# A change to a kernel

A Trainium2 kernel in raw Bass. Each change is traced through the code before it is run; then its result is given, and at the end why.

## The inputs

From the reference program:

~~~python
D_MODEL = 1024
BATCH = 1
SEQ = 512
DEPTH = 1
MEM_LEN = 256
EPS = 1e-6
SSD_INNER = 2 * D_MODEL
SSD_HEAD_DIM = 64
SSD_HEADS = SSD_INNER // SSD_HEAD_DIM
SSD_GROUPS = 4
SSD_HPG = SSD_HEADS // SSD_GROUPS
SSD_STATE = 128
SSD_CONV = 5
SSD_CHUNK = 128
SSD_XBC = SSD_INNER + 2 * SSD_GROUPS * SSD_STATE
ATTN_HEAD_DIM = 64
ATTN_Q_HEADS = D_MODEL // ATTN_HEAD_DIM
ATTN_KV_HEADS = 4
ATTN_GQA = ATTN_Q_HEADS // ATTN_KV_HEADS
ATTN_WIDTH = ATTN_Q_HEADS * ATTN_HEAD_DIM
ATTN_KV_WIDTH = ATTN_KV_HEADS * ATTN_HEAD_DIM
ATTN_WINDOW = 128
ATTN_BLOCK = 128
ROPE_THETA = 10000.0
XATTN_HEADS = 4
XATTN_HEAD_DIM = D_MODEL // XATTN_HEADS
FFN_HIDDEN = ((8 * D_MODEL + 3 * 256 - 1) // (3 * 256)) * 256
IN_SPLITS = (SSD_INNER, SSD_XBC, SSD_HEADS, SSD_HEADS, ATTN_WIDTH, ATTN_KV_WIDTH, ATTN_KV_WIDTH, 2 * D_MODEL)
IN_WIDTH = SSD_INNER + SSD_XBC + 2 * SSD_HEADS + ATTN_WIDTH + 2 * ATTN_KV_WIDTH + 2 * D_MODEL
D_MIX = D_MODEL
HGRN_W = D_MIX // 2
HGRN_HEADS = 4
def setup_inputs(seed=0):
    out = dict(first_inputs(seed))
    for name, value in second_inputs(seed + 1).items():
        if name != "x":
            out[name + "_2"] = value
    return out
def setup_inputs(seed=0):
    import zlib
    import numpy as np
    out = dict(_drawn_inputs(seed))
    spreads = {}
    factors = {'ssd_norm_g': 4.028,
     'attn_sink': 8.0,
     'norm_xattn_g': 8.0,
     'norm_mem_g': 8.0,
     'norm_ffn_g': 2.973,
     'ffn1_norm_2': 5.291,
     'mix_norm_2': 2.78,
     'lb_param_2': 8.0,
     'hgrn_out_norm_2': 8.0,
     'xattn_norm_2': 8.0,
     'mem_norm_2': 8.0,
     'ffn2_norm_2': 22.592,
     'final_norm_2': 8.077}
    for name, (base, spread) in spreads.items():
        noise = np.random.default_rng([zlib.crc32(name.encode()), seed]).standard_normal(out[name].shape)
        drawn = base * np.exp(spread * noise) if base else spread * noise
        out[name] = __import__('jax').numpy.asarray(drawn.astype(out[name].dtype))
    for name, factor in factors.items():
        out[name] = (out[name] * factor).astype(out[name].dtype)
    return out
~~~

## The kernel

This version passes the check below. Parts that the changes do not touch are left out, as marked.

~~~python
from contextlib import ExitStack
import concourse.bass as bass
from concourse import mybir
F32 = mybir.dt.float32
F32R = mybir.dt.float32r
I32 = mybir.dt.int32
ACT = mybir.ActivationFunctionType
ALU = mybir.AluOpType
AX = mybir.AxisListType
P = 128
S = 512
BASE = 17408
EPS = 1e-6
# ... lines 14 to 22 left out
class Counts:
    def __init__(self, make):
        self.make, self.sems, self.count, self.when, self.latest, self.full = make, {}, {}, {}, {}, False
    def up(self, engine, name, events, by):
        if name not in self.sems:
            self.sems[name] = self.make("s_" + name)
        self.count[name] = self.count.get(name, 0) + by
        for event in events:
            self.when[event] = (self.sems[name], self.count[name])
        if by == 1:
            self.latest[engine] = (self.sems[name], self.count[name])
        return self.sems[name], by
    def at(self, *event):
        if event not in self.when:
            assert not self.full, event
            return NONE
        return self.when[event]
    def mark(self, engine, label):
# ... lines 41 to 46 left out
    def wait_ge(self, sem, n):
        if n and self.seen.get(id(sem), 0) < n:
            self.seen[id(sem)] = n
            self.engine.wait_ge(sem, n)
# ... lines 51 to 59 left out
    def new(self, *key):
        self.use[key] = self.n
        self.n += 1
# ... lines 63 to 65 left out
def build(nc, io, scr):
    with ExitStack() as ctx:
# ... lines 68 to 72 left out
        at = T.at
# ... lines 74 to 88 left out
        acc = at_kb(114, [P, S], name="acc")
# ... lines 90 to 148 left out
        qb_, ke, kN = (at_kb(192 + 2 * i, [P, S], name="hw") for i in range(3))
        state = [None] + [at_kb(198 + 0.5 * i, [P, P], name="state") for i in range(3)]
        lvl = at_kb(199.5, [P, 7, P], name="lvl")
        osq = at_kb(203, [P, S], name="osq")
# ... lines 153 to 155 left out
        main, side = Ring(bank[0:4]), Ring(bank[4:8])
        tmp = Ring([at_kb(106 + i * 2, [P, S], name="T") for i in range(4)])
        zb = Ring([at_kb(kb, [P, S], name="zb") for kb in (139, 155)])
        W = Ring([at_kb(182 + 2 * i, [P, S], name="W") for i in range(3)])
        def V(name, i=0, n=1):
            o = VEC[name] + i
            return vec[:, o:o + n]
        def free(ring, name, n):
            return at(name, "free", n - len(ring.tiles)) if n >= len(ring.tiles) else NONE
        def v4(ap):
            return ap.rearrange("p (c t) -> p c t", c=4)
        def v8(ap):
            return ap.rearrange("p (h d) -> p h d", h=8)
        def b64(ap):
            return ap.unsqueeze(2).to_broadcast([P, 8, 64])
# ... lines 171 to 180 stand in the diff
        for i in range(2):
            weights(f"q{i}", columns("w_in", i, 5184), 8, "mix")
        weights("k", [(io["w_in"], 6208, 256)], 8, "mix")
        weights("v", [(io["w_in"], 6464, 256)], 8, "mix", nat=True)
        for i in range(4):
            weights(f"xs{i}", columns("w_in", i, 2048), 8, "mix", "pool")
        weights("C", columns("w_in", 9), 8, "mix", "pool")
        weights("B", columns("w_in", 8), 8, "mix", "pool")
        weights("dt", [(io["w_in"], 5120, 64)], 8, "mix", "pool", nat=True)
        for n, c0 in (("ga", 7744), ("gs", 6720)):
            for i in range(2):
                weights(f"{n}{i}", columns("w_in", i, c0), 8, "mix")
# ... lines 193 to 202 left out
        for i in range(2):
            weights(f"xq1{i}", columns("w_xattn_q", i), 8, "xat")
        for i in range(4):
            weights(f"mkv2{i}", columns("w_kv_mem_2", i), 8, "m2", nat=i >= 2, ntok=256)
        for i in range(2):
            weights(f"xo1{i}", columns("w_xattn_out", i), 8, "xo1")
        def ffn_weights(tag, g, gc, u, uc, down):
            for i in range(11):
                weights(f"{tag}{i}", [(io[g], gc + 256 * i, 256), (io[u], uc + 256 * i, 256)], 8, tag)
            for i in range(2):
                weights(f"{tag}d{i}", columns(down, i), 22, "h" + tag)
        ffn_weights("fa", "w_ffn_in", 0, "w_ffn_in", 2816, "w_ffn_out")
        ffn_weights("fb", "ffn1_gate_2", 0, "ffn1_up_2", 0, "ffn1_down_2")
# ... lines 216 to 222 stand in the diff
            weights(f"xo2{i}", columns("w_o_mem_2", i), 8, "xo2")
        ffn_weights("fc", "ffn2_gate_2", 0, "ffn2_up_2", 0, "ffn2_down_2")
        NS = len(slots)
        X8h, X8l = [xh[:, k, :] for k in range(8)], [xl[:, k, :] for k in range(8)]
        OPERAND = {n: (X8h, X8l) for n in ("mix", "xat", "fa", "fb", "mix2", "xat2", "fc")}
# ... lines 228 to 237 left out
        def step(kind, *args):
            ORDER.append((kind, args))
# ... lines 240 to 259 left out
        def flush():
            while jobs or aged:
                pump()
            settle()
# ... lines 264 to 274 left out
        def run_beside(points):
            point()
            for g in list(beside):
                g[2] += g[1] / points
                while g[2] >= 1 and g in beside:
                    g[2] -= 1
                    if next(g[0], "end") == "end":
                        beside.remove(g)
        def start(gen, rate):
            beside.append([gen, rate, 0.0])
            return beside[-1]
        def drain(g):
            if g in beside:
# ... lines 288 to 297 stand in the diff
                    step("mm", name, j, m)
                    if i == g["ids"][-1]:
                        evict(m)
                    if m == (g["M"] - 1) // 2:
                        pump()
                    run_beside(g["M"])
                if j == 0 and late:
                    late.pop(0)()
        def square(tag, k):
            tmp.new("sq", tag, k)
            step("square", tag, k)
        def norm(tag, lag=1):
            def first():
# ... lines 311 to 319 left out
        def residual(tag, base):
            def evict(m):
                k = base + m
                step("residual", tag, k)
                if tag != "fin":
                    step("x_split", tag, k)
                    soon(1, "x_lo", tag, k)
                square(tag, k)
                if tag == "fb":
                    square("fb2", k)
            return evict
# ... lines 331 to 357 left out
        def ev_q(base):
            def evict(m):
# ... lines 360 to 409 left out
        def ev_conv(j):
            step("conv_in", j)
            def conv():
                tmp.new("ac", j)
                step("conv", j)
                def silu():
# ... lines 416 to 418 left out
                    def turn():
# ... lines 420 to 424 left out
        def ev_gate(key, base):
            def evict(m):
# ... lines 427 to 447 left out
        def ev_ba(base):
            def evict(m):
# ... lines 450 to 527 left out
        def ev_z(g):
            def evict(m):
# ... lines 530 to 537 left out
        def memory(tag, runs):
# ... lines 539 to 549 left out
            def ev(kind, i):
                def evict(m):
# ... lines 552 to 569 left out
        for _ in range(3):
# ... lines 571 to 577 left out
        def ev_bs(base):
            def evict(m):
# ... lines 580 to 588 left out
        def cross(tag, out, filler):
# ... lines 590 to 609 left out
            first = start(heads((0, 1)), 2)
            gemm(f"xq{tag}1", lambda m: step("xq_out", tag, 4 + m))
            drain(first)
            second = start(heads((2, 3)), 2 if filler else 4)
            if filler:
                memory(2, second)
                drain(second)
# ... lines 617 to 623 left out
        def ffn(tag, out):
            if tag == "fb":
                def first():
# ... lines 627 to 631 left out
                    def both():
# ... lines 633 to 635 left out
                        def scale():
# ... lines 637 to 647 left out
            for i in range(11):
                def evict(m, i=i):
# ... lines 650 to 657 left out
            for b in range(2):
                gemm(f"{tag}d{b}", residual(out, 4 * b))
# ... lines 660 to 663 left out
        step("mark", "mixer2")
        step("bounds")
        def ev_f(m):
            step("f_out", m)
            def job():
                tmp.new("f", m)
# ... lines 670 to 676 stand in the diff
            def evict(m):
                step("h_out", kind, m)
# ... lines 679 to 689 stand in the diff
            def conv():
                tmp.new("uc", m)
                step("u_conv", m)
            jobs.append(conv)
        def ev_b(m):
            tmp.new("b", m)
            step("b_out", m)
            soon(1, "b_split", m)
# ... lines 698 to 764 stand in the diff
        settle()
        for k in (0, 3, 6):
            step("fin_gain", k)
        side.new("rms", "fin")
        tmp.new("diag", "fin")
        step("rms", "fin")
        side.new("spread", "fin")
        step("mark", "Rfin")
# ... lines 773 to 778 left out
        RNS = {tag: (Rn1, 1.0 / 1024) for tag in ("xat", "fa", "fb", "xat2", "fc", "fin")}
        RNS.update({"mix": (Rn, 1.0 / 1024), "mix2": (Rn, 1.0 / 1024), "m1": (Rmn, 1.0 / 1024), "m2": (Rmn, 1.0 / 1024),
                    "h": (small[:, 20:24], 1.0 / 128)})
        RES = {"mix": (None, None, "mix"), "xat": ("bs", None, "xat"), "fa": ("heads1", None, "ffn"),
# ... lines 783 to 787 left out
        LEVEL = (64, 32, 16, 8, 4, 2, 1)
        ON_POOL = (0, 3, 6)
        ENGINES = ("pe", "act", "dve", "pool")
        def tensor(e, w):
            def up(name, *events):
                return T.up("pe", name, events, 1)
            def mm(out, l, r, start, stop, skip=False):
                return e.matmul(out, l, r, start=start, stop=stop, skip_group_check=skip)
            def weight_tile(name, j, m):
                g = G[name]
                i, n = g["ids"][j], g["n"]
                u, b = main(name, m)
                h, l = whi[i % NH], wlo[i % NH]
                xh_, xl_ = OPERAND[g["X"]]
                out = b[:, 0:n] if g["nat"] else b[:, 0:g["ntok"]]
                last = i == g["ids"][-1]
                w.wait_ge(*at("w lo", i))
# ... lines 805 to 820 stand in the diff
                    ins.then_inc(*up("gemm", ("full", name, m), ("w used", i)))
                elif last:
                    ins.then_inc(*up("gemm", ("full", name, m)))
                elif m == g["M"] - 1:
                    ins.then_inc(*up("gemm", ("w used", i)))
            def column_sums(b, sums, width):
                for c in range(width // P):
                    ins = mm(b[:, c:c + 1], sums[:, chunk(c)], ones[:, 0:1], True, True)
                return ins
            def rms(*tag):
                u, b = side("rms", *tag)
                sums, width = SUMS[tag[0]]
                w.wait_ge(*at("cst"))
                w.wait_ge(*free(side, "side", u))
                w.wait_ge(*at("sum", *tag, 7) if tag[0] != "h" else at("h sq", tag[1]))
                column_sums(b, sums, width).then_inc(*up("rms_sum", ("rms sum", *tag)))
# ... lines 837 to 839 left out
            def spread(tag):
# ... lines 841 to 845 left out
                mm(b[:, 0:width], ones, t[:, 0:width], True, True).then_inc(
# ... lines 847 to 859 left out
            def p_turn(i, j):
# ... lines 861 to 866 left out
                ins.then_inc(*up("p_turn", ("p turn", i, j)))
# ... lines 868 to 877 left out
            def turn(j):
# ... lines 879 to 884 left out
                ins.then_inc(*up("turn", ("turn", j)))
# ... lines 886 to 901 left out
            def state_(g, i):
# ... lines 903 to 907 left out
                mm(b[:], BN[:, g, chunk(c)], xw[i % 2][:], True, True).then_inc(*up("state", ("state", g, i)))
            def decay(g, c, half):
                if half == 0:
# ... lines 911 to 914 left out
                    mm(b[:, 0:P], BT[:, g, chunk(c)], CT[:, g, chunk(c)], True, True).then_inc(
# ... lines 916 to 940 left out
            def across_(g, c):
                for d, H in ((0, HF[c]), (1, HB[c])):
# ... lines 943 to 947 left out
                    mm(b[:], CT[:, g, chunk(c)], H[:], True, True).then_inc(*up("off", ("off", g, c, d)))
            def y_turn(j):
# ... lines 950 to 955 left out
                ins.then_inc(*up("y_turn", ("y turn", j)))
# ... lines 957 to 966 left out
            def x_turn(tag, h, t):
                u, b = side("xt", tag, h, t)
                w.wait_ge(*free(side, "side", u))
                w.wait_ge(*at("x scale", tag, h))
                for qb in range(4):
                    ins = e.transpose(b[:, chunk(qb)], xp[h % 2][:, qb, chunk(t)], ident)
                ins.then_inc(*up("x_turn", ("x turn", tag, h, t)))
# ... lines 974 to 982 left out
            def diagonal(h):
# ... lines 984 to 989 left out
                ins.then_inc(*up("level", ("diagonal", h)))
            def select(h, li):
                u, b = side("lv", h, li)
                n, t = W(h, li)
                w.wait_ge(*free(side, "side", u))
                w.wait_ge(*at("level k", h, li))
                w.wait_ge(*at("level q", h, li))
                for c in range(4):
                    ins = mm(b[:, chunk(c)], t[:, chunk(c)], t[:, chunk(c)], True, True)
                ins.then_inc(*up("level", ("level", h, li), ("W", "free", n)))
            def ke_turn(h):
                u, b = side("ke", h)
                w.wait_ge(*free(side, "side", u))
                w.wait_ge(*at("ke", h))
                for c in range(3):
                    ins = e.transpose(b[:, chunk(c)], ke[:, chunk(c)], ident)
                ins.then_inc(*up("h_tail", ("ke turn", h)))
            def h_states(h):
# ... lines 1008 to 1011 left out
                for c in range(3):
                    ins = mm(b[:, chunk(c)], kN[:, chunk(c)], vi[:, c, chunk(h)], True, True)
                ins.then_inc(*up("h_tail", ("h states", h)))
            def h_read(h):
                u, o = side("ho", h)
# ... lines 1017 to 1019 left out
                w.wait_ge(*at("qb", h))
                for c in range(4):
                    ins = mm(o[:, chunk(c)], vi[:, c, chunk(h)], SC[h % 2][:, c, :], True, c == 0)
# ... lines 1023 to 1029 stand in the diff
                mm(b[:], ones, osq[:], True, True).then_inc(*up("h_tail", ("h spread", h)))
            does = {"mm": weight_tile, "rms": rms, "two_rms": two_rms, "spread": spread, "scores": scores, "p_turn": p_turn,
# ... lines 1032 to 1038 stand in the diff
                elif kind in does:
                    does[kind](*args)
        def scalar(e, w):
            def up(name, *events):
                return T.up("act", name, events, 1)
            def copy(out, in_, scale=None):
                if scale is None:
                    return e.activation(out, in_, ACT.Copy)
                return e.activation(out, in_, ACT.Copy, scale=scale)
            def first():
                w.wait_ge(*at("vec"))
                copy(nsink[:], V("sink", 0, 16), -1.0).then_inc(*up("nsink", ("nsink",)))
            def weight(i):
                pieces, k, lo = slots[i]
# ... lines 1053 to 1056 left out
                copy(whi[i % NH][:, :, 0:n], raw[i % NR][:, :, 0:n]).then_inc(*up("w_hi", ("w hi", i)))
            def x_split(tag, k):
                label, scale, gain = RES[tag]
# ... lines 1060 to 1068 left out
                copy(xh[:, k, :], xT[:, k, :], g).then_inc(*up("x_hi", ("x hi", tag, k)))
            def square(tag, k):
# ... lines 1071 to 1083 left out
                e.activation(t[:, 0:wide], src, ACT.Square, scale=gain).then_inc(*up("square", ("square", tag, k)))
            def rms(*tag):
                rn, scale = RNS[tag[0]]
                w.wait_ge(*at("rms mean", *tag))
                e.activation(rn, rn, ACT.Sqrt).then_inc(*up("rms_sqrt", ("rms sqrt", *tag)))
            def two_rms():
                rms("fb")
                w.wait_ge(*at("rms2 mean"))
                e.activation(Rn2, Rn2, ACT.Sqrt).then_inc(*up("rms_sqrt", ("rms2 sqrt",)))
            def spread(tag):
# ... lines 1094 to 1104 left out
                copy(out[:, 0:width], b[:, 0:width]).then_inc(*up("R", ("R", tag), ("side", "free", u)))
            def q_out(k):
                u, b = main(f"q{k // 4}", k % 4)
                w.wait_ge(*at("full", f"q{k // 4}", k % 4))
                copy(q[:, k, :], b[:]).then_inc(*up("q_out", ("q out", k), ("main", "free", u)))
            def k_out(m):
                u, b = main("k", m)
                w.wait_ge(*at("full", "k", m))
                copy(kr[:, m, :], b[:]).then_inc(*up("q_out", ("q out", 8 + m), ("main", "free", u)))
            def v_out(m):
                u, b = main("v", m)
                w.wait_ge(*at("full", "v", m))
                w.wait_ge(*at("rn", "mix"))
                copy(v[:, m, :], b[:, 0:256], Rn[:, m:m + 1]).then_inc(*up("v_out", ("v out", m), ("main", "free", u)))
# ... lines 1119 to 1127 left out
            def p_turn(i, j):
# ... lines 1129 to 1131 left out
                w.wait_ge(*at("p turn", i, j))
                if i:
                    w.wait_ge(*at("pv", i - 1))
                copy(pt[j][:], b[:]).then_inc(*up("o_out", ("pt", i, j), ("side", "free", u)))
# ... lines 1136 to 1152 left out
            def turn(j):
# ... lines 1154 to 1249 left out
            def y_scale(g):
                w.wait_ge(*at("y mean", g))
                e.activation(ss[:, 4 * g:4 * g + 4], ss[:, 4 * g:4 * g + 4], ACT.Sqrt).then_inc(*up("y_act", ("y sqrt", g)))
            def y_turn(j):
# ... lines 1254 to 1257 left out
                w.wait_ge(*at("y turn", j))
                copy(yh[j][:], b[:], V("gssd", j)).then_inc(*up("branch_hi", ("y hi", j)))
            def bs_out(k):
                n, t = tmp("bs", k)
                w.wait_ge(*at("y turn", 15))
                w.wait_ge(*at("bs sum", k))
                copy(gh[:, k, :], t[:]).then_inc(*up("branch_hi", ("g hi", k)))
            def m_split(tag, k):
                w.wait_ge(*at("pe", f"mem{tag}"))
                w.wait_ge(*at("m in", f"m{tag}", k))
                copy(mh[:, k, :], mt[:, k, :], V("mem" if tag == 1 else "mem_2", k)).then_inc(
                    *up("m_hi", ("m hi", tag, k)))
            def mv_out(tag, i, m):
# ... lines 1271 to 1273 left out
                w.wait_ge(*at("rn", f"m{tag}"))
                w.wait_ge(*at("full", f"mkv{tag}{2 + i}", m))
                copy(t[:], b[:], Rmn[:, m:m + 1]).then_inc(*up("mv_out", ("mv out", tag, i, m), ("main", "free", u)))
            def x_scores(tag, h, half):
# ... lines 1278 to 1280 left out
                for t in range(2):
                    qb = 2 * half + t
                    ins = e.activation(xp[h % 2][:, qb, :], b[:, t * 256:t * 256 + 256], ACT.Exp, bias=s[:, 1, qb:qb + 1],
                                       scale=0.0625, accum_out=s[:, 2, qb:qb + 1])
                ins.then_inc(*up("x_exp", ("x exp", tag, h, half), ("side", "free", u)))
            def x_turn(tag, h, t):
                u, b = side("xt", tag, h, t)
                w.wait_ge(*at("x turn", tag, h, t))
# ... lines 1289 to 1292 left out
                copy(xpt[2 * (h % 2) + t][:], b[:]).then_inc(*up("xpt", ("xpt", tag, h, t), ("side", "free", u)))
            def x_pv(tag, h, dv):
                u, b = side("xo", tag, h, dv)
                w.wait_ge(*at("x pv", tag, h, dv))
                copy(xoh[:, 2 * h + dv, :], b[:]).then_inc(*up("xo_hi", ("xo hi", tag, 2 * h + dv)))
# ... lines 1298 to 1301 left out
            def ffn_up(tag, j):
# ... lines 1303 to 1306 left out
                copy(hh[j][:], t[:]).then_inc(*up("h_hi", ("h hi", tag, j)))
# ... lines 1308 to 1315 left out
            def f_log(m):
# ... lines 1317 to 1319 left out
            def h_silu(kind, m):
# ... lines 1321 to 1324 left out
                e.activation(t[:], dst[:, m, :], ACT.Tanh, scale=0.5 / c).then_inc(*up("mixer2_act", ("h tanh", kind, m)))
            def i_out(m):
# ... lines 1327 to 1329 left out
                w.wait_ge(*at("rn", "mix2"))
                w.wait_ge(*at("full", "hi", m))
                copy(vi[:, m, :], b[:], Rn[:, m:m + 1]).then_inc(*up("v_in", ("v in", m), ("main", "free", u)))
            def b_split(m):
                n, t = tmp("b", m)
                w.wait_ge(*at("b conv", m))
                copy(wh[4 + m][:], t[:]).then_inc(*up("branch_hi", ("w2 hi", 4 + m)))
            def level(h, li):
                n, t = W(h, li)
                w.wait_ge(*at("level in", h, li))
                e.activation(t[:], t[:], ACT.Exp).then_inc(*up("level_exp", ("level exp", h, li)))
            def ends(h):
                last = v4(bb[:, h, :])
                w.wait_ge(*at("ke in", h))
                e.activation(ke[:], ke[:], ACT.Exp).then_inc(*up("head_act", ("ke exp", h)))
                if h:
                    w.wait_ge(*at("h read", h - 1))
                    w.wait_ge(*at("h state", h - 1, 3))
                e.activation(qb_[:], bb[:, h, :], ACT.Exp).then_inc(*up("head_act", ("qb exp", h)))
                e.activation(dec[:], last[:, :, 127], ACT.Exp).then_inc(*up("head_act", ("dec", h)))
            def ke_turn(h):
# ... lines 1351 to 1366 stand in the diff
                w.wait_ge(*at("h gated", h))
                copy(wh[h][:], osq[:]).then_inc(*up("branch_hi", ("w2 hi", h)))
            def fin_gain(k):
                w.wait_ge(*at("res", "fin", k))
                copy(xT[:, k, :], xT[:, k, :], V("fin_2", k)).then_inc(*up("fin_gain", ("fin gain", k)))
            does = {"vec": first, "constants": identity, "w": weight, "x_split": x_split, "square": square, "rms": rms,
                    "two_rms": two_rms, "spread": spread, "q_out": q_out, "k_out": k_out, "v_out": v_out,
                    "softmax": softmax, "p_turn": p_turn, "pv": pv, "silu": silu, "turn": turn, "gate": gate,
# ... lines 1375 to 1385 left out
        def vector(e, w):
            def up(name, *events):
                return T.up("dve", name, events, 1)
            def tt(out, a, b, op):
                return e.tensor_tensor(out, a, b, op)
            def ts(out, a, s1, s2, op0, op1=None):
                if op1 is None:
                    return e.tensor_scalar(out, a, s1, None, op0)
                return e.tensor_scalar(out, a, s1, s2, op0, op1)
            def stt(out, a, s, b, op0, op1):
                return e.scalar_tensor_tensor(out, a, s, b, op0, op1)
            def first():
                w.wait_ge(*at("vec"))
                tt(gboth[:], V("fin", 0, 8), V("ffn1_2", 0, 8), ALU.mult).then_inc(*up("bounds", ("gboth",)))
            def weight(i):
                pieces, k, lo = slots[i]
# ... lines 1402 to 1407 left out
            def x_lo(tag, k):
# ... lines 1409 to 1411 left out
                stt(xl[:, k, :], xT[:, k, :], g, xh[:, k, :].bitcast(F32), ALU.mult, ALU.subtract).then_inc(
                    *up("x_lo", ("x lo", tag, k)))
            def square(tag, k):
# ... lines 1415 to 1419 left out
                w.wait_ge(*at("sum", tag, k - 1))
                tt(sums[:, 0:width], sums[:, 0:width], t[:, 0:width], ALU.add).then_inc(
                    *up("sum", ("sum", tag, k), ("tmp", "free", n)))
            def mean(*tag):
                u, b = side("rms", *tag)
                rn, scale = RNS[tag[0]]
                n = SUMS[tag[0]][1] // P
                w.wait_ge(*at("rms sum", *tag))
                ts(rn, b[:, 0:n], scale, EPS, ALU.mult, ALU.add).then_inc(
                    *up("norm", ("rms mean", *tag), ("side", "free", u)))
                w.wait_ge(*at("rms sqrt", *tag))
                e.reciprocal(rn, rn).then_inc(*up("norm", ("rn", *tag)))
            def diagonals(tag, rn):
                n, t = tmp("diag", tag)
                w.wait_ge(*free(tmp, "tmp", n))
                w.wait_ge(*at("rn", tag))
# ... lines 1436 to 1439 left out
            def rms(tag):
                mean(tag)
                diagonals(tag, RNS[tag][0])
            def two_rms():
                mean("fb")
                u, b = side("rms", "fb2")
                w.wait_ge(*at("rn", "fb"))
                w.wait_ge(*at("rms sum", "fb2"))
                stt(Rn2, b[:, 0:4], 1.0 / 1024, Rn1, ALU.mult, ALU.mult).then_inc(
# ... lines 1449 to 1452 left out
                ts(Rn2, Rn2, EPS, None, ALU.add).then_inc(*up("norm", ("rms2 mean",)))
                w.wait_ge(*at("rms2 sqrt"))
                e.reciprocal(Rn3, Rn2).then_inc(*up("norm", ("rn2", 2)))
                w.wait_ge(*at("rn2", 2))
                tt(Rn3, Rn3, Rn1, ALU.mult).then_inc(*up("norm", ("rn", "fb2")))
# ... lines 1458 to 1779 left out
            def residual(tag, k):
                scale = RES[tag][1]
                name = f"{SUM_OF[tag]}{k // 4}"
                u, b = main(name, k % 4)
                x = xT[:, k, :]
                w.wait_ge(*at("full", name, k % 4))
                if tag == "xat":
                    w.wait_ge(*at("x again", k))
                elif tag == "mix2":
                    w.wait_ge(*at("x scaled"))
                else:
                    w.wait_ge(*at("res", BEFORE[tag], k))
                if scale is None:
                    ins = tt(x, x, b[:], ALU.add)
                else:
                    ins = stt(x, b[:], scale, x, ALU.mult, ALU.add)
                ins.then_inc(*up("res", ("res", tag, k), ("main", "free", u)))
            def bounds():
# ... lines 1798 to 1805 left out
                tt(lbt[:, 3, :], lbt[:, 1, :], lbt[:, 2, :], ALU.add).then_inc(*up("bounds", ("lb sum",)))
                w.wait_ge(*at("lb sum"))
                e.reciprocal(lbt[:, 4, :], lbt[:, 3, :]).then_inc(*up("bounds", ("lb inverse",)))
# ... lines 1809 to 1811 left out
                ts(lbt[:, 6, :], lbt[:, 5, :], -1.0, 1.0, ALU.mult, ALU.add).then_inc(*up("bounds", ("lb",)))
# ... lines 1813 to 1817 left out
            def f_gate(m):
# ... lines 1819 to 1821 left out
                ts(t[:], t[:], oml[:, m:m + 1], lb_[:, m:m + 1], ALU.mult, ALU.add).then_inc(*up("f_gate", ("f", m)))
                w.wait_ge(*at("f", m))
                ts(kk_[:, m, :], t[:], -1.0, 1.0, ALU.mult, ALU.add).then_inc(*up("f_gate", ("f gate", m)))
            def f_log(m):
# ... lines 1826 to 1830 left out
            def h_out(kind, m):
# ... lines 1832 to 1835 left out
                stt(dst[:, m, :], b[:], c, R[:], ALU.mult, ALU.mult).then_inc(
                    *up("mixer2_in", ("h out", kind, m), ("main", "free", u)))
            def h_silu(kind, m):
# ... lines 1839 to 1841 left out
                stt(dst, t[:], 1.0, dst, ALU.add, ALU.mult).then_inc(
# ... lines 1843 to 1857 left out
            def u_conv(m):
# ... lines 1859 to 1863 left out
                ts(t[:], u, k2, None, ALU.mult).then_inc(*up("u_conv", ("u conv", m, 0)))
                w.wait_ge(*at("u conv", m, 0))
                stt(t[:, 1:S], u[:, 0:S - 1], k1, t[:, 1:S], ALU.mult, ALU.add).then_inc(*up("u_conv", ("u conv", m, 1)))
                w.wait_ge(*at("u conv", m, 1))
                stt(t[:, 2:S], u[:, 0:S - 2], k0, t[:, 2:S], ALU.mult, ALU.add).then_inc(*up("u_conv", ("u conv", m, 2)))
# ... lines 1869 to 1874 left out
            def b_lo(m):
                n, t = tmp("b", m)
                w.wait_ge(*at("w2 hi", 4 + m))
                tt(wl[4 + m][:], t[:], wh[4 + m][:].bitcast(F32), ALU.subtract).then_inc(
                    *up("branch_lo", ("x lo", "w2", 4 + m), ("tmp", "free", n)))
            def diagonal(h):
                u, b = side("dg", h)
                if h >= 2:
                    w.wait_ge(*at("h read", h - 2))
                w.wait_ge(*at("cst"))
                w.wait_ge(*at("diagonal", h))
                tt(SC[h % 2][:], v4(b[:]), ident.unsqueeze(1).to_broadcast([P, 4, P]), ALU.mult).then_inc(
                    *up("selected", ("selected", h, -1), ("side", "free", u)))
            def halves(ap, L):
                v = ap.rearrange("p (n x) -> p n x", x=2 * L)
                return v[:, :, 0:L], v[:, :, L:2 * L]
            def level(h, li):
                L = LEVEL[li]
                n, t = W(h, li)
                b = bb[:, h, :].rearrange("p (n x) -> p n x", x=2 * L)
                ref = b[:, :, L - 1:L].to_broadcast([P, S // (2 * L), L])
                b0, b1 = halves(bb[:, h, :], L)
                t0, t1 = halves(t[:], L)
                w.wait_ge(*free(W, "W", n))
# ... lines 1899 to 1908 stand in the diff
                w.wait_ge(*at("selected", h, li - 1))
                e.copy_predicated(SC[h % 2][:], lvl[:, li, :].bitcast(I32).unsqueeze(1).to_broadcast([P, 4, P]),
                                  v4(b[:])).then_inc(*up("selected", ("selected", h, li), ("side", "free", u)))
# ... lines 1912 to 1918 stand in the diff
            def h_states(h):
                u, b = side("hst", h)
                w.wait_ge(*at("h states", h))
                w.wait_ge(*at("dec", h))
                if h:
                    w.wait_ge(*at("h read", h - 1))
                e.tensor_copy(state[1][:], b[:, 0:P]).then_inc(*up("head", ("h state", h, 1)))
                for c in (1, 2):
                    w.wait_ge(*at("h state", h, c))
                    ins = stt(state[c + 1][:], state[c][:], dec[:, c:c + 1], b[:, chunk(c)], ALU.mult, ALU.add)
                    if c == 1:
                        ins.then_inc(*up("head", ("h state", h, 2)))
# ... lines 1931 to 1938 stand in the diff
                ins.then_inc(*up("head", ("h diag", h)))
            def h_norm(h):
# ... lines 1941 to 1947 stand in the diff
                tt(wl[h][:], osq[:], wh[h][:].bitcast(F32), ALU.subtract).then_inc(
                    *up("branch_lo", ("x lo", "w2", h), ("w2 lo", h)))
            def out(k):
# ... lines 1951 to 1954 left out
                stt(xT[:, k, :], xT[:, k, :], V("fin_2", k), R[:], ALU.mult, ALU.mult).then_inc(*up("out", ("out", k)))
            does = {"vec": first, "w": weight, "x_lo": x_lo, "square": square, "rms": rms, "two_rms": two_rms,
# ... lines 1957 to 1960 left out
                    "decayed": decayed, "within": within_, "across": across_, "z_out": z_out, "z_gate": z_gate,
                    "y_scale": y_scale, "y_turn": y_turn, "bs_out": bs_out, "bs_lo": bs_lo, "m_split": m_split,
                    "mk_out": mk_out, "xq_out": xq_out, "x_scores": x_scores, "x_scale": x_scale, "x_pv": x_pv,
# ... lines 1964 to 1971 stand in the diff
                elif kind in does:
                    does[kind](*args)
        def gpsimd(e, w):
            def up(name, *events):
                return T.up("pool", name, events, 1)
            def tt(out, a, b, op):
                return e.tensor_tensor(out, a, b, op)
            def weight(i):
                pieces, k, lo = slots[i]
                if lo != "pool":
# ... lines 1982 to 1986 left out
            def square(tag, k):
                n, t = tmp("sq", tag, k)
# ... lines 1989 to 1992 left out
                if k:
                    w.wait_ge(*at("sum", tag, k - 1))
                    tt(sums[:, 0:width], sums[:, 0:width], t[:, 0:width], ALU.add).then_inc(
                        *up("sum_pool", ("sum", tag, k), ("tmp", "free", n)))
                    return
                label = {"m1": "mem1", "m2": "mem2", "mix": None, "fb2": "fad"}.get(tag) or RES.get(tag, [None])[0]
# ... lines 1999 to 2004 stand in the diff
                t = qs[i % 4]
                w.wait_ge(*at("half in", i))
                w.wait_ge(*at("sin"))
# ... lines 2008 to 2031 left out
            def dt_x(g, c):
                n = 4 * g + c
                w.wait_ge(*at("dt"))
                w.wait_ge(*at("aT lo"))
# ... lines 2036 to 2041 left out
            def within_(g, c, half):
# ... lines 2043 to 2046 left out
                tt(v8(x), v8(x), b64(V("dskip", 8 * g, 8)), ALU.mult).then_inc(*up("scan_pool", ("skip", g, c)))
# ... lines 2048 to 2068 left out
                w.wait_ge(*at("u conv", m, 2))
                e.tensor_copy(cu[:, m, :], t[:]).then_inc(*up("conv2_pool", ("u there", m), ("tmp", "free", n)))
            def b_out(m):
                n, t = tmp("b", m)
# ... lines 2073 to 2079 stand in the diff
                k0 = kk_[:, h, :].rearrange("p (n x) -> p n x", x=2 * L)[:, :, 0:L]
                w.wait_ge(*at("f gate", h))
                w.wait_ge(*at("level exp", h, li))
                tt(t0, t0, k0, ALU.mult).then_inc(*up("level_k", ("level k", h, li)))
            def ends(h):
                w.wait_ge(*at("f gate", h))
                w.wait_ge(*at("ke exp", h))
                tt(ke[:], ke[:], kk_[:, h, :], ALU.mult).then_inc(*up("head_pool", ("ke", h)))
# ... lines 2088 to 2090 left out
            def h_gate(h):
                w.wait_ge(*at("h normed", h))
                w.wait_ge(*at("h silu", "g", h))
                tt(osq[:], osq[:], sg[:, h, :], ALU.mult).then_inc(*up("head_pool", ("h gated", h)))
            def out(k):
                if k not in ON_POOL:
                    return
                w.wait_ge(*at("R", "fin"))
                w.wait_ge(*at("fin gain", k))
# ... lines 2100 to 2106 stand in the diff
                elif kind in does:
                    does[kind](*args)
        def sync(e, w):
            def up(name, *events):
                return T.up("sp", "d_" + name, events, 16)
            def vectors():
                e.dma_start(vec[:], io["vecs"]).then_inc(*up("vec", ("vec",)))
            def load(i):
                pieces, k, lo = slots[i]
                if i >= NR:
                    w.wait_ge(*at("w hi", i - NR))
                    w.wait_ge(*at("w lo", i - NR))
# ... lines 2119 to 2152 left out
            def ga_load(k):
                w.wait_ge(*at("gate there", "ga", k))
                w.wait_ge(*at("x lo", "o", k))
# ... lines 2156 to 2175 left out
            def x_again():
                w.wait_ge(*at("y turn", 15))
# ... lines 2178 to 2188 left out
            def m_load(tag, k):
                w.wait_ge(*at("w used", G["z3" if tag == 1 else "xq11"]["ids"][1]))
# ... lines 2191 to 2241 left out
        def _(e):
            sync(e, Waits(e))
        @block.scalar
        def _(e):
            scalar(e, Waits(e))
        @block.vector
        def _(e):
            vector(e, Waits(e))
        @block.gpsimd
        def _(e):
            gpsimd(e, Waits(e))
        @block.tensor
        def _(e):
# ... lines 2255 to 2262 left out
def constants():
# ... lines 2264 to 2274 left out
    lv = []
    for L in (64, 32, 16, 8, 4, 2, 1):
# ... lines 2277 to 2318 left out
~~~

## The check

Each version is built for the chip and then run in the instruction-level simulator with its race detector on. The run must end, and the outputs must be finite and agree with the reference within bounds. A version can fail by a data race, a semaphore race, a deadlock, NaN or inf, wrong values, a read of memory that it has not written, or a refusal by the build. The simulator fills memory that was never written with NaN and refuses most reads of bytes that still belong to an earlier tile.

## Change 1, to the kernel above

~~~diff
--- before.py
+++ after.py
@@ -171,10 +171,10 @@
         def chunk(c):
             return slice(c * P, (c + 1) * P)
         slots, G = [], {}
-        def weights(name, pieces, nk, X, lo="dve", nat=False, ntok=S):
+        def weights(name, pieces, nk, X, lo="dve", nat=False, ntok=S, order=None):
             n = sum(p[2] for p in pieces)
             ids = list(range(len(slots), len(slots) + nk // 2))
-            slots.extend((pieces, k, lo) for k in range(0, nk, 2))
+            slots.extend((pieces, k, lo) for k in order or range(0, nk, 2))
             G[name] = dict(ids=ids, n=n, X=X, nat=nat, ntok=ntok, M=ntok // P if nat else n // P)
         def columns(w, i, c0=0):
             return [(io[w], c0 + 512 * i, 512)]
@@ -216,7 +216,7 @@
         for n, i in (("hf", 1), ("hq", 0), ("hi", 2), ("hg", 3), ("hc", 5), ("hu", 6), ("hb", 4)):
             weights(n, columns("w_in_2", i), 8, "mix2", "dve" if n == "hf" else "pool", nat=n == "hi")
         for i in range(2):
-            weights(f"ho{i}", columns("w_out_2", i), 8, "w2")
+            weights(f"ho{i}", columns("w_out_2", i), 8, "w2", order=(0, 4, 6, 2))
         for i in range(2):
             weights(f"xq2{i}", columns("w_q_mem_2", i), 8, "xat2")
         for i in range(2):
@@ -288,10 +288,12 @@
                 for _ in g[0]:
                     point()
                 beside.remove(g)
-        def gemm(name, evict):
+        def gemm(name, evict, last=None):
             g = G[name]
             for j, i in enumerate(g["ids"]):
                 split_to(i + 3)
+                if last and i == g["ids"][-1]:
+                    drain(last)
                 for m in range(g["M"]):
                     if j == 0:
                         main.new(name, m)
@@ -670,7 +672,10 @@
                 step("f_sig", m)
                 def second():
                     step("f_gate", m)
-                    return lambda: step("f_log", m)
+                    def third():
+                        step("f_log", m)
+                        f_there.add(m)
+                    return third
                 return second
             jobs.append(job)
         def ev_silu(kind):
@@ -679,11 +684,10 @@
                 def job():
                     tmp.new("hs", kind, m)
                     step("h_silu", kind, m)
-                    if kind == "g":
-                        g_there.add(m)
+                    (g_there if kind == "g" else q_there).add(m)
                 jobs.append(job)
             return evict
-        g_there = set()
+        f_there, q_there, g_there = set(), set(), set()
         def ev_u(m):
             tmp.new("u", m)
             step("u_out", m)
@@ -698,67 +702,64 @@
             soon(2, "b_lo", m)
         LEVELS = (64, 32, 16, 8, 4, 2, 1)
         def recur():
-            def finish(h):
-                side.new("ke", h)
-                step("ke_turn", h)
-                yield
-                side.new("hst", h)
-                step("h_states", h)
-                yield
-                side.new("ho", h)
-                step("h_read", h)
-                yield
-                side.new("rms", "h", h)
-                step("h_rms", h)
-                yield
-                side.new("hsp", h)
-                step("h_norm", h)
-                while h not in g_there:
-                    yield
-                step("h_gate", h)
-                yield
             seq = [(h, li) for h in range(4) for li in range(7)]
-            tail = None
-            for n in range(len(seq) + 2):
+            for n in range(len(seq) + 8):
                 if n < len(seq):
                     h, li = seq[n]
+                    while li == 0 and not (h in f_there and h in q_there):
+                        yield
                     if li == 0:
                         side.new("dg", h)
                         step("diagonal", h)
                     W.new(h, li)
                     step("level", h, li)
-                if n >= 2:
-                    h, li = seq[n - 2]
-                    side.new("lv", h, li)
-                    step("select", h, li)
-                    if tail and li < 5:
-                        if next(tail, "end") == "end":
-                            tail = None
-                    if li == 5 and tail:
-                        for _ in tail:
-                            yield
-                        tail = None
-                    if li == 5:
-                        step("ends", h)
-                    if li == 6:
-                        tail = finish(h)
+                if 3 <= n < len(seq) + 3:
+                    step("choose", *seq[n - 3])
+                if 1 <= n <= len(seq):
+                    step("level_mul", *seq[n - 1])
+                if 2 <= n <= len(seq) + 1:
+                    side.new("lv", *seq[n - 2])
+                    step("select", *seq[n - 2])
+                h, li = n // 7, n % 7
+                if li == 3 and h < 4:
+                    step("ends", h)
+                if li == 5 and h < 4:
+                    side.new("ke", h)
+                    step("ke_turn", h)
+                if li == 6 and h < 4:
+                    side.new("hst", h)
+                    step("h_states", h)
+                h -= 1
+                if h >= 0 and li == 2:
+                    side.new("ho", h)
+                    step("h_read", h)
+                if h >= 0 and li == 3:
+                    side.new("rms", "h", h)
+                    step("h_rms", h)
+                if h >= 0 and li == 4:
+                    step("h_diag", h)
+                if h >= 0 and li == 5:
+                    side.new("hsp", h)
+                    step("h_spread", h)
+                if h >= 0 and li == 6:
+                    step("h_norm", h)
+                if n >= 7 and li == 0 and n > 7:
+                    while n // 7 - 2 not in g_there:
+                        yield
+                    step("h_gate", n // 7 - 2)
                 yield
-            for _ in tail:
-                yield
+            step("h_gate", 3)
         gemm("hf", ev_f)
         gemm("hq", ev_silu("q"))
+        rec = start(recur(), 1.75)
         gemm("hi", lambda m: step("i_out", m))
-        flush()
-        rec = start(recur(), 3)
         gemm("hg", ev_silu("g"))
         gemm("hc", lambda m: step("c_out", m))
-        flush()
         gemm("hu", ev_u)
         gemm("hb", ev_b)
-        drain(rec)
+        step("mark", "rec")
+        gemm("ho0", residual("xat2", 0), last=rec)
         settle()
-        step("mark", "rec")
-        gemm("ho0", residual("xat2", 0))
         gemm("ho1", residual("xat2", 4))
         cross(2, "fc", False)
         ffn("fc", "fin")
@@ -805,16 +806,17 @@
                 if j == 0:
                     w.wait_ge(*free(main, "main", u))
                 for kk in range(2):
-                    k = 2 * j + kk
+                    k = slots[i][1] + kk
+                    first = j == 0 and kk == 0
                     w.wait_ge(*at("x lo", g["X"], k))
                     if g["nat"]:
                         a, c = xh_[k][:, chunk(m)], xl_[k][:, chunk(m)]
-                        mm(out, a, h[:, kk, 0:n], k == 0, False)
+                        mm(out, a, h[:, kk, 0:n], first, False)
                         mm(out, a, l[:, kk, 0:n], False, False)
                         ins = mm(out, c, h[:, kk, 0:n], False, last and kk == 1)
                     else:
                         a, c = h[:, kk, chunk(m)], l[:, kk, chunk(m)]
-                        mm(out, a, xh_[k], k == 0, False)
+                        mm(out, a, xh_[k], first, False)
                         mm(out, a, xl_[k], False, False)
                         ins = mm(out, c, xh_[k], False, last and kk == 1)
                 if last and m == g["M"] - 1:
@@ -1023,7 +1025,7 @@
                     if c:
                         ins = mm(o[:, chunk(c)], state[c][:], qb_[:, chunk(c)], False, True)
                 ins.then_inc(*up("h_tail", ("h read", h)))
-            def h_norm(h):
+            def h_spread(h):
                 u, b = side("hsp", h)
                 w.wait_ge(*free(side, "side", u))
                 w.wait_ge(*at("h diag", h))
@@ -1032,7 +1034,7 @@
                     "pv": pv, "turn": turn, "cum": cum, "state": state_, "decay": decay, "within": within_,
                     "across": across_, "y_turn": y_turn, "x_scores": x_scores, "x_turn": x_turn, "x_pv": x_pv,
                     "diagonal": diagonal, "select": select, "ke_turn": ke_turn, "h_states": h_states,
-                    "h_read": h_read, "h_rms": lambda h: rms("h", h), "h_norm": h_norm}
+                    "h_read": h_read, "h_rms": lambda h: rms("h", h), "h_spread": h_spread}
             for kind, args in ORDER:
                 if kind == "mark":
                     T.mark("pe", args[0])
@@ -1351,16 +1353,18 @@
                 u, b = side("ke", h)
                 w.wait_ge(*at("ke turn", h))
                 if h:
-                    w.wait_ge(*at("h read", h - 1))
+                    w.wait_ge(*at("h states", h - 1))
                 copy(kN[:, 0:384], b[:, 0:384]).then_inc(*up("head_act", ("kN", h), ("side", "free", u)))
             def h_read(h):
                 u, b = side("ho", h)
                 w.wait_ge(*at("h read", h))
-                copy(ke[:], b[:]).then_inc(*up("head_act", ("h o", h), ("side", "free", u)))
+                if h:
+                    w.wait_ge(*at("h normed", h - 1))
+                copy(acc[:], b[:]).then_inc(*up("head_act", ("h o", h), ("side", "free", u)))
                 w.wait_ge(*at("h o", h))
                 if h:
                     w.wait_ge(*at("w2 lo", h - 1))
-                e.activation(osq[:], ke[:], ACT.Square).then_inc(*up("head_act", ("h sq", h)))
+                e.activation(osq[:], acc[:], ACT.Square).then_inc(*up("head_act", ("h sq", h)))
             def h_gate(h):
                 w.wait_ge(*at("selected", h, 6))
                 w.wait_ge(*at("h read", h))
@@ -1899,10 +1903,14 @@
                 w.wait_ge(*at("f scan", h))
                 tt(t1, b1, ref, ALU.subtract)
                 tt(t0, ref, b0, ALU.subtract).then_inc(*up("level_dve", ("level in", h, li)))
+            def level_mul(h, li):
+                L = LEVEL[li]
+                n, t = W(h, li)
+                t1 = halves(t[:], L)[1]
                 w.wait_ge(*at("h silu", "q", h))
                 w.wait_ge(*at("level exp", h, li))
                 tt(t1, t1, halves(hq_[:, h, :], L)[1], ALU.mult).then_inc(*up("level_dve", ("level q", h, li)))
-            def select(h, li):
+            def choose(h, li):
                 u, b = side("lv", h, li)
                 w.wait_ge(*at("lvl in"))
                 w.wait_ge(*at("level", h, li))
@@ -1912,7 +1920,7 @@
             def ends(h):
                 last = v4(bb[:, h, :])
                 if h:
-                    w.wait_ge(*at("h normed", h - 1))
+                    w.wait_ge(*at("ke turn", h - 1))
                 w.wait_ge(*at("f scan", h))
                 tt(v4(ke[:]), last[:, :, 127:128].to_broadcast([P, 4, P]), last, ALU.subtract).then_inc(
                     *up("head", ("ke in", h)))
@@ -1931,8 +1939,15 @@
                     else:
                         ins.then_inc(*up("head", ("h state", h, 3), ("side", "free", u)))
             def h_rms(h):
-                mean("h", h)
+                u, b = side("rms", "h", h)
+                rn, scale = RNS["h"]
+                w.wait_ge(*at("rms sum", "h", h))
+                ts(rn, b[:, 0:4], scale, EPS, ALU.mult, ALU.add).then_inc(
+                    *up("head", ("rms mean", "h", h), ("side", "free", u)))
+            def h_diag(h):
                 rn = RNS["h"][0]
+                w.wait_ge(*at("rms sqrt", "h", h))
+                e.reciprocal(rn, rn).then_inc(*up("head", ("rn", "h", h)))
                 w.wait_ge(*at("rn", "h", h))
                 for c in range(4):
                     ins = ts(osq[:, chunk(c)], ident, rn[:, c:c + 1], None, ALU.mult)
@@ -1941,7 +1956,7 @@
                 u, b = side("hsp", h)
                 w.wait_ge(*at("h o", h))
                 w.wait_ge(*at("h spread", h))
-                stt(osq[:], ke[:], V("hn", h), b[:], ALU.mult, ALU.mult).then_inc(
+                stt(osq[:], acc[:], V("hn", h), b[:], ALU.mult, ALU.mult).then_inc(
                     *up("head", ("h normed", h), ("side", "free", u)))
             def h_gate(h):
                 w.wait_ge(*at("w2 hi", h))
@@ -1964,8 +1979,8 @@
                     "ffn_gate": ffn_gate, "ffn_up": ffn_up, "h_lo": h_lo, "x_scaled": x_scaled, "residual": residual,
                     "bounds": bounds, "f_out": f_out, "f_gate": f_gate, "f_log": f_log, "h_out": h_out,
                     "h_silu": h_silu, "c_out": c_out, "u_out": u_out, "u_conv": u_conv, "b_out": b_out, "b_lo": b_lo,
-                    "diagonal": diagonal, "level": level, "select": select, "ends": ends, "h_states": h_states,
-                    "h_rms": h_rms, "h_norm": h_norm, "h_gate": h_gate, "out": out}
+                    "diagonal": diagonal, "level": level, "level_mul": level_mul, "choose": choose, "ends": ends, "h_states": h_states,
+                    "h_rms": h_rms, "h_diag": h_diag, "h_norm": h_norm, "h_gate": h_gate, "out": out}
             for kind, args in ORDER:
                 if kind == "mark":
                     T.mark("dve", args[0])
@@ -1999,6 +2014,8 @@
                 if label:
                     for other in ("pe", "dve", "act"):
                         w.wait_ge(*at(other, label))
+                if tag == "xat2":
+                    w.wait_ge(*at("h normed", 3))
                 e.tensor_copy(sums[:, 0:width], t[:, 0:width]).then_inc(
                     *up("sum_pool", ("sum", tag, k), ("tmp", "free", n)))
             def rotate(i):
@@ -2073,7 +2090,7 @@
                 w.wait_ge(*at("u there", m))
                 w.wait_ge(*at("b in", m))
                 tt(t[:], t[:], cu[:, m, :], ALU.mult).then_inc(*up("conv2_pool", ("b conv", m)))
-            def level(h, li):
+            def level_mul(h, li):
                 L = LEVEL[li]
                 n, t = W(h, li)
                 t0 = t[:].rearrange("p (n x) -> p n x", x=2 * L)[:, :, 0:L]
@@ -2100,7 +2117,7 @@
                 tt(xT[:, k, :], xT[:, k, :], R[:], ALU.mult).then_inc(*up("out_pool", ("out", k)))
             does = {"w": weight, "square": square, "rotate": rotate, "weigh": weigh, "state": state_, "dt_x": dt_x,
                     "within": within_, "across": across_, "ffn_gate": ffn_gate, "u_conv": u_conv, "b_out": b_out,
-                    "level": level, "ends": ends, "h_gate": h_gate, "out": out}
+                    "level_mul": level_mul, "ends": ends, "h_gate": h_gate, "out": out}
             for kind, args in ORDER:
                 if kind == "mark":
                     T.mark("pool", args[0])
~~~

### Trace

1. Hunks in order.
- `weights(..., order=None)`: slot k order for `ho0`/`ho1` becomes (0, 4, 6, 2).
- `gemm(..., last)`: drains a side generator before the last slot.
- `f_there`, `q_there`, `g_there`: gates on the recurrence.
- `recur()`: rewritten as a pipeline of level, choose, level_mul, select and the head tail. It touches side banks 4 to 7, the W ring, `ke`, `kN`, `osq`, `acc`, `state` and `SC`. Two `flush()` calls are gone and mark "rec" moves earlier.
- PE `weight_tile`: k comes from `slots[i][1]`, start comes from `first`; `h_spread` is renamed.
- ACT: `kN` waits on "h states"; `h_read` writes `acc` instead of `ke`.
- DVE: `level` is split, `select` becomes `choose`, `ends` waits on "ke turn", `h_rms` is split.
- Pool: `square` for "xat2" waits on "h normed" 3; `level_mul` is renamed.

2. Weight order. For `ho0`, j=0 has k=0,1, j=1 has 4,5, j=2 has 6,7, j=3 has 2,3. `first = j == 0 and kk == 0` puts the start flag on exactly one matmul per output tile, the first issued, so the bank's bits are cleared once. The stop flag stays on slot j=3, kk=1. For the other gemms `order or range(0, nk, 2)` gives k = 2j + kk as before. Sound.

3. W ring, 3 tiles. `level` n waits for the free of n-3, raised by PE `select` n-3, stepped in trip n-1. That select waits on "level k" and "level q" of n-3, stepped in trip n-2. No wait points forward in `ORDER`.

4. Can the side ring of four banks deadlock? First trips: dg u0; lv0 u1 (n=2); lv1 u2; lv2 u3; n=5 lv3 u4 and ke u5, needing u0 and u1 (choose 0 at n=3). n=6: lv4 u6 needs u2, hst u7 needs u3 (choose 2 at n=5). n=7: dg u8 needs u4 (choose 3 at n=6). Middle, renumbered from n=12: lv10 u0, ke u1, hsp u2, lv11 u3, hst u4 at n=13 needs choose 10, stepped earlier in trip 13. At n=14 lv12 u6 needs u2, freed by `h_norm(0)` at n=13. At n=17 rms u11 needs u7 (lv13), choose at n=16. At n=20 hst needs lv17, choose earlier in trip 20. Every wait points backwards.

5. Shared buffers. `ke`: DVE `ends` h overwrites after "ke turn" h-1, the PE's last read, since `h_read` now uses `acc`. `kN`: ACT waits on "h states" h-1, its reader. `qb_` and `dec` keep the waits on "h read" and "h state" h-1. `SC`: `h_read(h)` is stepped at n=7h+9, in the same trip as choose (h,6) but after it. `state[1]` waits on "h read" h-1. These are ordered.

6. `acc`. ACT overwrites it for head h after "h normed" h-1, the DVE's read. The other printed use is as sums; the first "xat2" write on Pool now waits on "h normed" 3, and the drain puts those steps before the evictions. What else waits on mark "rec" is in lines left out; it is not guessed at.

7. Is `vi` ready for `h_states(0)` at n=6? The rate gives 1.75/4 = 0.4375 per tile, and 16 tiles of `hi` give exactly 7 trips at most. The seventh falls after the last `evict`, so `i_out` is already in `ORDER`. `hi` through `hb` give up to 35 trips, far beyond the n=21 that `ho0` j=0 needs for heads 0 and 1.

8. `osq` per head. `h_diag` writes it after "rn", and "rms sum" has passed; PE `h_spread` reads it; `h_norm` writes after "h spread"; Pool gates in place; ACT and DVE read; ACT `h_read(h+1)` squares into it only after "w2 lo" h. `h_gate(0)` is at n=14, `h_read(1)` at n=16. One gate per head would therefore be closed. How many gates are there?

9. Count of `h_gate` steps. `range(len(seq) + 8)` is range(36), so n ends at 35. The name `li` is rebound to `n % 7`. The condition `n >= 7 and li == 0 and n > 7` holds at n=14, 21, 28 and 35, giving `n // 7 - 2` = 0, 1, 2 and 3. At n=35 `step("h_gate", 3)` is issued. After the loop `step("h_gate", 3)` is issued again. `step` is printed as a bare `ORDER.append((kind, args))`, with no removal of duplicates.

10. Effect on Pool. Twice: wait "h normed" 3, wait "h silu" g 3, then `tt(osq[:], osq[:], sg[:, h, :], ALU.mult)`. Both waits are already met on the second visit, and `Waits.wait_ge` even drops them because `seen` is not below n. So the second multiply reads and rewrites `osq` right behind the first multiply's write, with no wait on its semaphore between them. The kernel elsewhere waits on an engine's own result before reading it, as in ACT `at("h o", h)` and DVE `at("rn", "h", h)`.

11. Does another engine separate them? `up` overwrites `when[("h gated", 3)]` with the later count, so a lookup after complete counting gives ACT the second multiply's value. ACT then copies twice into `wh[3]`, also without a wait between, and DVE subtracts twice into `wl[3]`. Nothing makes the second Pool multiply wait on ACT or on the first. On silicon the Trainium skill says each Q7 core finishes its share of an instruction before starting the next, so equal partitions would come in order; the overlap is still unordered by any semaphore.

12. Even if the pair runs in order, `osq` becomes normed × sg × sg, and `wh[3]`, `wl[3]` carry a doubly gated head 3 into `ho0` and `ho1`. That is finite but wrong. No hang follows, since Pool never waits on ACT here.

13. Weighing. Ring order, weight order and the `acc` reuse hold. The duplicated gate of head 3 is certain on every schedule. The detector meets the unordered write and read of `osq` (then the repeated writes of `wh[3]` and `wl[3]`) while the kernel runs, before outputs are compared. The forecast is a data race, with wrong values as the runner-up if same-engine order on Pool is accepted.

Verdict before the run: it fails with a data race (chance of passing: 6 in 100).

### Result

The version failed with a data race.

~~~text
RaceCondition: Single-core race (core 0)
READ(osq221_269) without proper synchronization with prior op WRITE(osq221_269) which is Pool instruction #316, but this READ is only synchronized with Pool instructions through #313.
Prior Instruction I-9842 :  PL TensorTensor wait:S[s_h_silu]>=8 out=[dt.float32@osq221_269_set:[[512, 128], [1, 512]]] in=[dt.float32@osq221_269_set:[[512, 128], [1, 512]], dt.float32@sg194_242_set+1536:[[2048, 128], [1, 512]]] op=AluOpType.mult  update:S[s_head_pool]++1
Current Instruction I-9843 :  PL TensorTensor out=[dt.float32@osq221_269_set:[[512, 128], [1, 512]]] in=[dt.float32@osq221_269_set:[[512, 128], [1, 512]], dt.float32@sg194_242_set+1536:[[2048, 128], [1, 512]]] op=AluOpType.mult  update:S[s_head_pool]++1
~~~

## Trying a fix

Steps 9 and 10 found this. I-9843 is the repeated Pool multiply, reading osq221_269 at #316's write while synchronized only through #313; sg194_242_set+1536 is head 3 at 512 per head. The trailing `step("h_gate", 3)` must go; the loop's copy keeps the `g_there` guard.

~~~diff
--- before.py
+++ after.py
@@ -749,5 +749,4 @@
                     step("h_gate", n // 7 - 2)
                 yield
-            step("h_gate", 3)
         gemm("hf", ev_f)
         gemm("hq", ev_silu("q"))
~~~

Trip 35 still issues `h_gate` for head 3, after `h_norm` in trip 34, so each head is gated once and Pool, ACT and DVE lose their repeated writes. `drain(last)` still runs that trip before the last slot of `ho0`. The patch adds no wait or allocation. The open risk is a reader of mark "rec", now placed before the recurrence ends, or of `acc` in left-out lines, which the first race may have hidden. Chance of passing: 77 in 100.

The patched version passed the check.

The run confirms that one gate per head ends the race and that no later fault hid behind it; the patched version was not run on a chip. The patch cures the fault and gives up no overlap. "must go" is too strong: `range(len(seq) + 7)` with the trailing step kept would also gate head 3 once, but without the `g_there` guard. "`drain(last)` still runs that trip" is not certain: `run_beside` may already have run it in the earlier slots of `ho0`. The risks named for mark "rec" and `acc` were guesses at left-out lines.

## Why change 1 failed

The rule that decides the case comes from the message: the check wants even a read on the same engine synchronized with the prior write, and program order on Pool does not count. Before the change `finish(h)` protected these lines: it issued `h_gate` once for each head. A mere wait between the two multiplies would silence the message and leave normed × sg × sg.

Both instructions start at the same partition, so each Q7 core rereads its own share, and the warning of the Trainium skill's GPSIMD page concerns another core's partitions; this overlap alone is not shown to harm a chip. The extra multiply would: head 3 is gated twice (not run).

The trace in hindsight. The forecast before the first run was right. Step 9 decided it by counting the gates, and step 10 showed the missing wait. Step 6 is false where it says "The other printed use is as sums": the only printed use of `acc` besides its allocation is in `h_read` and `h_norm`; the table `SUMS` is not printed, so that was inferred from the added Pool wait. Step 5, for `SC` and the PE reads of `kN`, rests on left-out waits, and step 11 rests on left-out code for how lookups see the later count. The patched version settles, for the simulator, the doubts over rings, weight order and `acc`. The doubled gating of step 12, and the repeated writes of `wh[3]` and `wl[3]`, are absent from it.

To carry over. When a loop is rewritten as a software pipeline with a step after it, list the trips at which each step fires up to the last value of the range, and check that the step after the loop is not already issued inside; an in-place multiply issued twice changes the value, and the check reports a race where neither a wait nor an explicit drain stands between the two.
